# A change to a kernel

A Trainium2 kernel in Tile. Each change is traced through the code before it is run; then its result is given, and at the end why.

## The inputs

From the reference program:

~~~python
D_MODEL = 1024
BATCH = 1
SEQ = 1024
DEPTH = 2
CHUNK = 64
Q_BLOCK = 128
MIX_WIDTH = D_MODEL
SSM_WIDTH = MIX_WIDTH // 2
SSM_GROUP_CH = 16
SSM_GROUPS = SSM_WIDTH // SSM_GROUP_CH
SSM_STATE = 64
ATTN_WIDTH = MIX_WIDTH - SSM_WIDTH
DIFF_HEADS = 4
DIFF_V_DIM = ATTN_WIDTH // DIFF_HEADS
DIFF_QK_DIM = DIFF_V_DIM // 2
QK_WIDTH = DIFF_HEADS * 2 * DIFF_QK_DIM
ROT_DIM = DIFF_QK_DIM // 4
ROT_HALF = ROT_DIM // 2
ROPE_THETA = 500000.0
IN_WIDTH = SSM_WIDTH + 2 * QK_WIDTH + ATTN_WIDTH
FFN_DIM = 2816
CONV_WIDTH = 3
EPS = 1e-6
kernel_name = "hybrid_s5_diffattn_convffn_trunk"
~~~

The reference program's inputs, by name, type and shape:

~~~text
x: float32 [1, 1024, 1024]
positions: int32 [1, 1024]
norm_mix: float32 [2, 1024]
w_in: float32 [2, 1024, 2048]
ssm_lambda_re: float32 [2, 32, 64]
ssm_lambda_im: float32 [2, 32, 64]
ssm_log_step: float32 [2, 32]
ssm_b_re: float32 [2, 32, 64, 16]
ssm_b_im: float32 [2, 32, 64, 16]
ssm_c_re: float32 [2, 32, 16, 64]
ssm_c_im: float32 [2, 32, 16, 64]
ssm_d: float32 [2, 32, 16]
ssm_w_glu: float32 [2, 512, 1024]
ssm_norm: float32 [2, 512]
lambda_q1: float32 [2, 64]
lambda_k1: float32 [2, 64]
lambda_q2: float32 [2, 64]
lambda_k2: float32 [2, 64]
attn_subln: float32 [2, 128]
w_out: float32 [2, 1024, 1024]
norm_ffn: float32 [2, 1024]
w_up: float32 [2, 1024, 5632]
w_conv: float32 [2, 3, 5632]
b_conv: float32 [2, 5632]
w_down: float32 [2, 2816, 1024]
norm_final: float32 [1024]
~~~

## The kernel

This version passes the check below. Parts that the changes do not touch are left out, as marked.

~~~python
import math
from contextlib import ExitStack
import concourse.bass as bass
import concourse.tile as tile
from concourse import mybir
from concourse.masks import make_identity
from concourse._compat import with_exitstack
F32 = mybir.dt.float32
F32R = mybir.dt.float32r
BF16 = mybir.dt.bfloat16
I32 = mybir.dt.int32
AF = mybir.ActivationFunctionType
ALU = mybir.AluOpType
AX = mybir.AxisListType
MAGIC = 12582912.0
TWO_PI = 2.0 * math.pi
PARTS = [6.0, 0.25, 0.03125, 0.001953125]
PARTS.append(TWO_PI - sum(PARTS))
LN2_HI = 0.693359375
LN2_LO = math.log(2.0) - LN2_HI
RSQRT_SEED = float(0x5F3759DF + 0x40000000 - 0x00400000)
DEPTH = 2
D = 1024
T = 1024
SSM = 512
NG = 32
NH = 4
FFN = 2816
NF = FFN // 128
EPS = 1e-6
ROT_HALF = 8
ROPE_THETA = 500000.0
DENSE = [("hv", 0), ("h", 1), ("u", 0), ("u", 1), ("h", 2), ("v", 1), ("h", 3)]
INV_FREQ = [1.0, 0.1939227432012558, 0.03760603070259094, 0.007292664609849453, 0.0014142135623842478, 0.00027424818836152554, 5.3182957344688475e-05, 1.0313385246263351e-05]
LG = 19
SY = 8
MASK = -(2.0 ** 100)
NW = 9
PAIRS = [2, 2, 2, 3]
NPAIR = sum(PAIRS)
TAIL = list(range(2 * NPAIR, NF))
UP_ORDER = ["11", "12", "s2", "s1", "s3", "22", "s4"]
DN_ORDER = ["11", "12", "s2", "s3", "s1", "22", "s4"]
PARTNER = {"11": "11", "12": "21", "s4": "22", "22": "t4", "s1": "t1", "s2": "t2", "s3": "t3"}
@with_exitstack
def trunk_kernel(ctx: ExitStack, tc: tile.TileContext, A: dict, out: bass.AP, dbg: dict):
    nc = tc.nc
    V, G, PE, dma = nc.vector, nc.gpsimd, nc.tensor, nc.sync.dma_start
    x_in = A["x"][0]
    P4 = ctx.enter_context(tc.tile_pool(name="p4", bufs=49))
    PC = ctx.enter_context(tc.tile_pool(name="pc", bufs=1))
    PW = ctx.enter_context(tc.tile_pool(name="pw", bufs=1))
    MM = ctx.enter_context(tc.tile_pool(name="mm", bufs=2, space=bass.MemoryType.PSUM))
    SM = ctx.enter_context(tc.tile_pool(name="sm", bufs=2, space=bass.MemoryType.PSUM))
    BG = ctx.enter_context(tc.tile_pool(name="bg", bufs=2, space=bass.MemoryType.PSUM))
    DR = ctx.enter_context(tc.tile_pool(name="dr", bufs=1, space=bass.MemoryType.DRAM))
    def s4(name):
        return P4.tile([128, 1024], F32, tag="s4", name=name)
    def w4(name):
        return s4(name)
    def mmt(name):
        return MM.tile([128, 1024], F32, tag="mm", name=name)
    def smt(name):
        return SM.tile([128, 512], F32, tag="sm", name=name)
    def bgt(name):
        return BG.tile([128, 512], F32, tag="bg", name=name)
    def tiny(name, n=32):
        assert n <= 32
        return PW.tile([128, 32], F32, tag="tiny", bufs=13, name=name)[:, :n]
    def few(name, n):
        assert n <= 8
        return PW.tile([128, 8], F32, tag="few", bufs=8, name=name)[:, :n]
    def pair(name, n):
        assert n <= 2
        return PW.tile([128, 2], F32, tag="pair", bufs=14, name=name)[:, :n]
    def wk(name, n):
        assert n <= 256
        return PW.tile([128, 256], F32, tag="wk", bufs=2, name=name)[:, :n]
    def act(o, i, f, **kw):
        return nc.scalar.activation(o, i, f, **kw)
    def tt(o, a, b, op):
        V.tensor_tensor(o, a, b, op=op)
    def ts(o, a, s1, s2, op0, op1):
        V.tensor_scalar(o, a, s1, s2, op0, op1)
    def stt(o, a, s, b, op0, op1):
        return V.scalar_tensor_tensor(o, a, s, b, op0, op1)
    MUL, ADD, SUB = ALU.mult, ALU.add, ALU.subtract
    def show(name, src):
        if name in dbg:
            dma(dbg[name], src)
    class Tasks:
        def __init__(self):
            self.q, self.late = [], []
        def store(self, dst, src):
            self.late.append((dst, src))
        def flush(self):
            late, self.late = self.late, []
            for dst, src in late:
                dma(dst, src)
        def add(self, gen):
            e = [gen, 0]
            self.q.append(e)
            return e
        def step(self, e):
            if e[1] > 0:
                e[1] -= 1
                return
            n = next(e[0], self)
            if n is self:
                self.q.remove(e)
            else:
                e[1] = n or 0
        def tick(self):
            self.flush()
            for e in list(self.q):
                self.step(e)
        def finish(self, *es):
            es = es or self.q
            while any(e in self.q for e in es):
                self.tick()
    bg = Tasks()
    store = bg.store
    ident = PC.tile([128, 128], F32, name="ident")
    make_identity(nc, ident)
    cst = PC.tile([128, 4], F32, name="cst")
# ... lines 126 to 131 left out
    msk = PC.tile([128, 192], BF16, name="msk")
# ... lines 133 to 149 left out
        V.tensor_single_scalar(t.bitcast(I32), t.bitcast(I32), 23, op=ALU.logical_shift_left)
        stt(o, q, 1.0, t, ADD, MUL)
    def red2pi(r, th, n, times):
        src = th
        for _ in range(times):
            k = tiny("rd_k", n)
            ts(k, src, 1.0 / TWO_PI, MAGIC, MUL, ADD)
            ts(k, k, -MAGIC, None, ADD, ALU.bypass)
            for p in PARTS:
                stt(r, k, -p, src, MUL, ADD)
                src = r
        ts(r, r, math.pi, -math.pi, ALU.min, ALU.max)
    def sincos(s, c, r, n):
        a = tiny("sc_a", n)
        act(s, r, AF.Sin)
        act(a, r, AF.Abs)
        act(c, a, AF.Sin, scale=-1.0, bias=halfpi)
    def newton(y, ss, n, inv, eps):
        mh = few("nw_m", n)
        a = few("nw_a", n)
        ts(mh, ss, -0.5 * inv, -0.5 * eps, MUL, ADD)
        V.tensor_single_scalar(a.bitcast(I32), mh.bitcast(I32), 1, op=ALU.logical_shift_right)
        ts(y.bitcast(I32), a.bitcast(I32), -1.0, RSQRT_SEED, MUL, ADD)
        for it in range(3):
            if n == 1:
                stt(a, y, mh, y, MUL, MUL)
            else:
                tt(a, y, y, MUL)
                tt(a, a, mh, MUL)
            if it < 2:
                stt(y, a, 1.5, y, ADD, MUL)
            else:
                stt(a, a, 0.5, y, ADD, MUL)
                tt(y, y, a, ADD)
    def split(dst, src, eng):
        hi, lo = dst[:, 0:512], dst[:, 512:1024]
        act(hi.bitcast(F32R), src, AF.Copy)
        eng.tensor_tensor(lo.bitcast(F32R), src, hi, op=SUB)
        return hi.bitcast(F32R), lo.bitcast(F32R)
    class Ring:
        def __init__(self, alloc, depth, stages):
            self.alloc, self.depth, self.extra = alloc, depth, stages
            self.loads, self.nload, self.jobs, self.made, self.pos = [], 0, [], [], 0
            self.fences = []
            self.early, self.nearly = 2, 0
        def load(self, fn):
            self.loads.append([fn, None])
            return len(self.loads) - 1
        def job(self, need, fn, pre=None):
            self.jobs.append((need, fn, pre))
        def src(self, h):
            return self.loads[h][1]
        def upto(self, n):
            while self.nload < min(n, len(self.loads)):
                e = self.loads[self.nload]
                e[1] = e[0]()
                self.nload += 1
        def pump(self, n):
            stop = min([len(self.jobs)] + self.fences[:1])
            while len(self.made) < min(n, stop):
# ... lines 210 to 218 left out
                self.upto(need + 1 + self.extra)
        def take(self, n=1):
            self.pump(self.pos + max(n, self.depth))
            r = self.made[self.pos:self.pos + n]
            self.pos += n
            return r
    class Seven:
        def __init__(self, ring, kind, srcs, need, eng):
            self.ring, self.kind, self.srcs, self.need, self.eng = ring, kind, srcs, need, eng
            self.tmp, self.v = None, {}
        def block(self, name):
            h, c = self.srcs[name]
            return self.ring.src(h)[:, c:c + 512]
        def job(self, need, name):
            def pre():
                self.v[name] = self.value(name)
            self.ring.job(need, lambda d: split(d, self.v.pop(name), self.eng(name)), pre)
        def value(self, name):
# ... lines 237 to 256 left out
            elif name == "t3":
                v = b("12")
                e.tensor_tensor(v, b("22"), v, op=SUB)
            elif name == "s4":
                v = b("12")
                e.tensor_tensor(v, v, self.tmp[:, 512:1024], op=SUB)
            else:
                v = b("21")
                e.tensor_tensor(v, self.tmp[:, 512:1024], v, op=SUB)
            return v
        def spill(self, dst):
            todo, summed, rounded = list(DN_ORDER), None, None
            while todo or summed or rounded:
                if rounded:
                    (n, v, d), rounded = rounded, None
                    self.eng(n).tensor_tensor(d[:, 512:1024].bitcast(F32R), v, d[:, 0:512], op=SUB)
                    store(dst[n], d)
                if summed:
                    (n, v), summed = summed, None
                    d = s4("ao")
                    act(d[:, 0:512].bitcast(F32R), v, AF.Copy)
                    rounded = n, v, d
                if todo:
                    n = todo.pop(0)
                    summed = n, self.value(n)
                yield
    class Held:
        def __init__(self, *tiles):
            self.tiles = tiles
        def src(self, h):
            return self.tiles[h]
    W = Ring(w4, NW, 2)
    A7 = Ring(lambda n: s4("a" + n), 8, 2)
    def wcols(w, k0, kn, c0, n):
        return w[k0 * 128:(k0 + kn) * 128, c0:c0 + n].rearrange("(k p) n -> p k n", p=128)
# ... lines 292 to 295 left out
            def load(k=k):
                st = s4("st")
                v = st.rearrange("p (k n) -> p k n", k=m)
                for src, c0 in parts:
                    dma(v[:, :, c0:c0 + src.shape[2]], src[:, k:k + m, :])
                return st
# ... lines 302 to 305 left out
    def take_plain(kn, n):
        per = 512 // n
        r = []
        for hi, lo in W.take(kn // per):
            for q in range(per):
                r.append((hi[:, q * n:q * n + n], lo[:, q * n:q * n + n]))
        return r
    def tile_load(src, name):
        def load():
            st = s4(name)
            dma(st if len(src.shape) == 2 else st.rearrange("p (k n) -> p k n", k=src.shape[1]), src)
            return st
        return load
    for l in range(DEPTH):
        w = A["w_in"][l]
        for kind, i in [(c, i) for kind, i in DENSE for c in kind]:
            if kind == "u":
                plain([(wcols(w, 0, 8, 256 * i, 256), 0)])
            elif kind == "v":
                plain([(wcols(w, 0, 8, 1536 + 256 * i, 256), 0)])
            else:
                plain([(wcols(w, 0, 8, 512 + 128 * i, 128), 0), (wcols(w, 0, 8, 1024 + 128 * i, 128), 128)])
        w = A["ssm_w_glu"][l]
# ... lines 329 to 333 left out
        sv = []
        for f in range(NF):
            h = [W.load(tile_load(wcols(A["w_up"][l], 0, 8, 128 * f + FFN * n, 128), "wu")) for n in range(2)]
            src = {"11": (h[0], 0), "12": (h[0], 512), "21": (h[1], 0), "22": (h[1], 512)}
            sv.append(Seven(W, "s", src, h[1], lambda name: G))
        order = [(f, n) for f in (0, 1) for n in UP_ORDER[:2]] + [(f, n) for f in (0, 1) for n in UP_ORDER[2:]]
        order += [(f, n) for f in range(2, NF) for n in UP_ORDER]
        W.fences.append(len(W.jobs) + len(UP_ORDER) + 2)
        for f, n in order:
            sv[f].job(sv[f].srcs["11" if n in ("11", "12") else "22"][0], n)
        W.fences.append(len(W.jobs))
        p0 = 0
        for np_ in PAIRS:
            sv = []
            for p in range(p0, p0 + np_):
                h = [W.load(tile_load(A["w_down"][l][128 * (2 * p + o):128 * (2 * p + o) + 128, :], "wd"))
                     for o in range(2)]
                src = {"11": (h[0], 0), "12": (h[0], 512), "21": (h[1], 0), "22": (h[1], 512)}
                sv.append(Seven(W, "t", src, h[1], lambda name: G))
            for n in DN_ORDER:
                for q in range(np_):
                    sv[q].job(sv[q].srcs["11" if n == "11" else "22"][0], PARTNER[n])
            p0 += np_
        for f in TAIL:
            h = W.load(tile_load(A["w_down"][l][128 * f:128 * f + 128, :], "wd"))
            for q in range(2):
                W.job(h, lambda d, h=h, q=q: split(d, W.src(h)[:, 512 * q:512 * q + 512], G))
    def mm3(o, l, r, first, last, go_on=False):
        PE.matmul(o, l[0], r[0], start=first, stop=False, skip_group_check=go_on)
        PE.matmul(o, l[0], r[1], start=False, stop=False, skip_group_check=go_on)
        PE.matmul(o, l[1], r[0], start=False, stop=last, skip_group_check=go_on)
    class Pieces:
        def __init__(self, name, kt, tn):
            self.name, self.kt, self.tn, self.t = name, kt, tn, {}
            assert kt * tn == 1024
        def tile(self, k, c):
            key = (k // self.kt, c // self.tn)
            if key not in self.t:
                self.t[key] = tuple(s4(f"{self.name}{q}") for q in "hl")
            return self.t[key]
        def put(self, k, kn, c, n, src, view=lambda v: v, eng=V):
            hi, lo = (view(t.rearrange("p (k n) -> p k n", k=self.kt)
                           [:, k % self.kt:k % self.kt + kn, c % self.tn:c % self.tn + n])
                      for t in self.tile(k, c))
            act(hi.bitcast(F32R), src, AF.Copy)
            eng.tensor_tensor(lo.bitcast(F32R), src, hi, op=SUB)
        def get(self, k, c, n):
            return tuple(t.bitcast(F32R).rearrange("p (k n) -> p k n", k=self.kt)
                         [:, k % self.kt, c % self.tn:c % self.tn + n] for t in self.tile(k, c))
        def tok(self, k, t):
            return self.get(k, 128 * t, 128)
    def gbc(src, name):
        g = s4(name)
        dma(g, src.partition_broadcast(128))
        return g
    squares, scaled, copies = [], [], []
    def norm_rows(xs, g, os):
        n = len(xs)
        ss, y = few("ss", n), few("rstd", n)
        for i, (x, o) in enumerate(zip(xs, os)):
            squares.append(act(o, x, AF.Square, accum_out=ss[:, i:i + 1]))
        newton(y, ss, n, 1.0 / D, EPS)
        for i, (x, o) in enumerate(zip(xs, os)):
            scaled.append(stt(o, x, y[:, i:i + 1], g, MUL, MUL))
    def turned(hs, k):
        n = 128 * len(hs)
        ps = bgt("nt")
        for q in range(2):
            for i, hn in enumerate(hs):
                PE.transpose(ps[:, q * n + 128 * i:q * n + 128 * i + 128],
                             hn[:, (k + q) * 128:(k + q + 1) * 128], ident)
        return ps[:, :2 * n].rearrange("p (k n) -> p k n", k=2)
    def norm_to(xs, g, H, ts_):
        hs = [s4("hn") for _ in xs]
        norm_rows(xs, g, hs)
        yield 1
        for k in range(0, 8, 2):
            H.put(k, 2, 128 * ts_[0], 128 * len(hs), turned(hs, k))
            if k % 4 == 2:
                yield
    cosr = PC.tile([128, 8, 8], F32, name="cosr")
    sinr = PC.tile([128, 8, 8], F32, name="sinr")
    def rope_tables():
        pos_i = tiny("pos_i", 8).bitcast(I32)
        dma(pos_i, A["positions"][0].rearrange("(t p) -> p t", p=128))
        pos_f = tiny("pos_f", 8)
        V.tensor_copy(pos_f, pos_i)
        frq = tiny("frq", 8)
        for i in range(ROT_HALF):
            G.memset(frq[:, i:i + 1], INV_FREQ[i])
        for h in range(2):
            th, r = tiny("th"), tiny("r")
            tt(th.rearrange("p (t f) -> p t f", f=8), frq.unsqueeze(1).to_broadcast([128, 4, 8]),
               pos_f[:, 4 * h:4 * h + 4].unsqueeze(2).to_broadcast([128, 4, 8]), MUL)
            red2pi(r, th, 32, 2)
            sincos(sinr[:, 4 * h:4 * h + 4, :].rearrange("p t f -> p (t f)"),
                   cosr[:, 4 * h:4 * h + 4, :].rearrange("p t f -> p (t f)"), r, 32)
    ud = [DR.tile([8, 128, 128], F32, name=f"ud{i}") for i in range(2 * 4)]
    yd = [DR.tile([128, 1024], F32, name=f"yd{i}") for i in range(2 * 4)]
    xm = [DR.tile([128, 1024], F32, name=f"xm{i}") for i in range(8)]
    gd = [[DR.tile([128, 1024], F32, name=f"gd{l}_{f}") for f in range(NF)] for l in range(2)]
    xd = [DR.tile([128, 1024], F32, name=f"xd{i}") for i in range(8)]
    ad = [[{n: DR.tile([128, 1024], F32, name=f"ad{l}_{p}_{n}") for n in DN_ORDER} for p in range(NPAIR)]
          for l in range(2)]
    pk = [[DR.tile([128, 512], F32, name=f"pk{l}_{b}") for b in range(16)] for l in range(2)]
    rt = [[[DR.tile([128, 1024], F32, name=f"rt{l}_{q}_{i}") for i in range(2)] for q in range(4)] for l in range(2)]
    pw1 = [[DR.tile([128, 384], F32, name=f"pw{l}_{b}") for b in range(16)] for l in range(2)]
    od = [[DR.tile([128, 1024], F32, name=f"od{l}_{h}") for h in range(NH)] for l in range(2)]
    kd = [[DR.tile([16, 8, 256], F32, name=f"kd{l}_{o}") for o in range(4)] for l in range(2)]
    def clear_kd():
        zero = s4("zero")
        G.memset(zero[0:16], 0.0)
        for l in range(2):
            for o in range(4):
                dma(kd[l][o][:, :, 0:128], zero[0:16].rearrange("p (g n) -> p g n", g=8))
    def s5_prelude(l, P):
        rw, pt, dt_ = s4("rw"), s4("pt"), s4("D8")
        def row(src, c):
            r = rw[0:32, c:c + 128]
            dma(r[:, 0:64], src)
            dma(r[:, 64:128], src)
            return r
        iota, ii = dt_[:, 512:640], dt_[:, 640:768].bitcast(I32)
        G.iota(ii, pattern=[[1, 128]], base=0, channel_multiplier=0)
        V.tensor_copy(iota, ii)
        rows_ = row(A["ssm_lambda_re"][l], 0), row(A["ssm_lambda_im"][l], 128)
        st = tiny("st")
        dma(st, A["ssm_log_step"][l].partition_broadcast(128))
        Xt, cnt = s4("X"), s4("cn")
        X = Xt.rearrange("p (s g c) -> p s g c", s=2, c=16)
        for s, nm in ((0, "ssm_b_re"), (1, "ssm_b_im")):
            src = A[nm][l].rearrange("g p c -> p g c")
            dma(X[0:64, s], src)
            dma(X[64:128, 1 - s], src)
        cn = cnt[:, 0:768].rearrange("p (o q n) -> p o q n", o=4, q=3)
        for q, nm in ((0, "ssm_c_re"), (1, "ssm_c_im"), (2, "ssm_c_re")):
            dma(cn[:, :, q, :], A[nm][l].rearrange("(o g) c p -> (g c) o p", o=4))
        D8 = dt_[0:16, 0:512]
        dma(D8, A["ssm_d"][l].rearrange("g c -> (g c)").partition_broadcast(16))
        yield 2
        ps = bgt("lrp")
        for i in range(2):
            PE.transpose(ps[:, 32 * i:32 * i + 32], rows_[i], ident[0:32, 0:32])
        lr, li = tiny("lrt"), tiny("lit")
        act(lr, ps[:, 0:32], AF.Copy)
        act(li, ps[:, 32:64], AF.Copy)
        step, mag = tiny("step"), tiny("mag")
        pexp(step, st, 32)
# ... lines 482 to 488 left out
        XC = XCt.rearrange("p (s g c) -> p s g c", s=2, c=16)
        for h in range(2):
            ps = bgt("ct")
            for o in range(2):
                PE.transpose(ps[:, 128 * o:128 * o + 128], cnt[:, 192 * (2 * h + o):192 * (2 * h + o) + 128], ident)
                PE.transpose(ps[:, 256 + 128 * o:384 + 128 * o],
                             cnt[:, 192 * (2 * h + o) + 64:192 * (2 * h + o) + 192], ident)
            act(XCt[:, 256 * h:256 * h + 256], ps[:, 0:256], AF.Copy)
            act(XCt[:, 512 + 256 * h:768 + 256 * h], ps[:, 256:512], AF.Copy, scale=nsgn)
        th, r = tiny("th"), tiny("r")
        tt(th, step, li, MUL)
# ... lines 500 to 503 left out
        f8 = tiny("f8")
        ts(f8, r, 8.0 / TWO_PI, None, MUL, ALU.bypass)
        k = tiny("f8k")
        ts(k, f8, MAGIC, -MAGIC, ADD, ADD)
        tt(f8, f8, k, SUB)
        fh, fl = pt[:, 704:736], pt[:, 736:768]
        c17 = 1.5 * 2.0 ** (23 - 17)
        ts(fh, f8, c17, -c17, ADD, ADD)
        tt(fl, f8, fh, SUB)
        P["rot"] = bg.add(s5_rotations(l, fh, fl, iota))
        Ar, Ai = (pt[:, c:c + 288].rearrange("p (t g) -> p t g", g=32) for c in (0, 288))
        G.memset(Ar[:, 0, :], 1.0)
# ... lines 516 to 518 left out
        mag8 = PW.tile([128, 32], F32, tag="mag8", bufs=2, name="mag8")
        tt(mag8, mag, mag, MUL)
        tt(mag8, mag8, mag8, MUL)
        tt(mag8, mag8, mag8, MUL)
        den, t1, t2, t3 = tiny("den"), tiny("t1"), tiny("t2"), tiny("t3")
        tt(t1, lr, lr, MUL)
        tt(t2, li, li, MUL)
        tt(den, t1, t2, ADD)
        V.reciprocal(den, den)
        am1 = tiny("am1")
        ts(am1, Ar[:, 1, :], -1.0, None, ADD, ALU.bypass)
        yield
        fq = pt[:, 576:704].rearrange("p (i g) -> p i g", g=32)
        tt(t1, am1, lr, MUL)
        tt(t2, Ai[:, 1, :], li, MUL)
        tt(t1, t1, t2, ADD)
# ... lines 535 to 556 left out
        Yt, tb = s4("Y"), s4("yb")
        Y = Yt.rearrange("p (s g c) -> p s g c", s=2, c=16)
        t4 = tb.rearrange("p (s g c) -> p s g c", s=2, c=16)
# ... lines 560 to 587 left out
    def s5_tables(l, P):
        Ar, Ai, XC, Y, D8 = (P[k] for k in ("Ar", "Ai", "XC", "Y", "D8"))
        def first(b):
            g2 = slice(2 * b, 2 * b + 2)
            ws = s4("ws")
# ... lines 593 to 616 left out
        def second(b, W4, Gt, wg):
# ... lines 618 to 625 left out
            W1 = PW.tile([128, 2, 192], F32, tag="W1", bufs=3, name="W1")
# ... lines 627 to 633 left out
        held = []
# ... lines 635 to 642 left out
    def s5_run(l, mag8, more, ready):
        quads, batches = {}, {}
        def load_quad(r):
            if r > 7:
                return
            UT = s4("UT")
            o, g4 = r // 2, slice(4 * (r % 2), 4 * (r % 2) + 4)
            dma(UT[:, 512:1024].rearrange("p (g m) -> p g m", g=4),
                ud[4 * l + o].rearrange("g p m -> p g m")[:, g4])
            for j in range(8):
                dma(UT[16 * j:16 * j + 16, 0:512].rearrange("p (g m) -> p g m", g=4),
                    kd[l][o][:, g4, (8 - j) * 16:(8 - j) * 16 + 128])
            quads[r] = UT
        def load_batch(b):
            if b > 15:
                return
            C = s4("C")
            for i in range(2):
                dma(C[:, 256 * i:256 * i + 256], rt[l][b // 4][i][:, 256 * (b % 4):256 * (b % 4) + 256])
            dma(C[:, 512:1024], pk[l][b])
            W1 = PW.tile([128, 2, 192], F32, tag="W1", bufs=3, name="W1m")
            dma(W1.rearrange("p g n -> p (g n)"), pw1[l][b])
            batches[b] = C, W1
        def states(b):
            C, W1 = batches[b]
            UT = quads[b // 2]
# ... lines 669 to 684 left out
        def results(b):
            C, _ = batches.pop(b)
# ... lines 687 to 730 left out
    def lam_of(l, P):
        P["nl"] = nl = PW.tile([128, 1], F32, tag="nl", bufs=2, name="nl")
        P["gs"] = gs = PW.tile([128, 128], F32, tag="gs", bufs=1, name="gs")
        yield 4
        L = wk("lamv", 256).rearrange("p (v d) -> p v d", v=4)
# ... lines 736 to 745 left out
        V.tensor_reduce(out=s, in_=L[:, 0:2, :], axis=AX.X, op=ADD)
# ... lines 747 to 751 left out
        t1, t2 = v[:, :, :, 0:8], v[:, :, :, 8:16]
# ... lines 753 to 766 left out
        lo, up = slice(0, 64), slice(64, 128)
        for half in range(2):
# ... lines 769 to 791 left out
    class Attend:
        def __init__(self, l, qk, done, P):
            self.l, self.qk, self.done, self.P = l, qk, done, P
            self.ops, self.v, self.live, self.fin, self.at, self.merged = {}, {}, {}, set(), 0, 0
        def prepare(self):
            for h in range(NH):
                while ("h", h) not in self.done or self.at < 8 * h - 3:
                    yield
                qr, kr = self.qk.pop(h)
                for t in (qr, kr):
                    rotary(t)
                yield
                self.ops[h] = yield from head_operands(qr, kr)
# ... lines 805 to 832 left out
        def weigh(self, h, i):
            n = 128 * (i + 1)
            p, s = self.live[h, i]
            r = pair("ar", 2)
            V.reciprocal(r, s)
            cf = pair("acf", 1)
            stt(cf, s[:, 0:1], self.P["nl"], r[:, 1:2], MUL, MUL)
            stt(p[0][:, :n], p[1][:, :n], cf, p[0][:, :n], MUL, ADD)
            self.live[h, i] = p[0], r
        def turn(self, h, i):
            p, r = self.live[h, i]
            wT = s4("wT")
            for b0 in range(0, i + 1, 4):
                bn = min(4, i + 1 - b0)
                ps = bgt("wt")
                for b in range(bn):
                    c = (b0 + b) * 128
                    PE.transpose(ps[:, 128 * b:128 * b + 128], p[:, c:c + 128], ident)
                act(wT[:, 128 * b0:128 * (b0 + bn)], ps[:, :128 * bn], AF.Copy)
            self.live[h, i] = wT, r
        def values(self, h, i):
            wT, r = self.live.pop((h, i))
            v = self.v[h]
            if i == 0:
                self.oh = s4("oh")
            if i % 4 == 0:
                self.ss = few("oss", 4)
            po = bgt("po")[:, 0:128]
            for b in range(i + 1):
                PE.matmul(po, wT[:, 128 * b:128 * b + 128], v[:, 128 * b:128 * b + 128],
                          start=b == 0, stop=b == i)
            j = wk("oj", 128)
            act(j, po, AF.Square, scale=r[:, 0:1], accum_out=self.ss[:, i % 4:i % 4 + 1])
            ts(self.oh[:, 128 * i:128 * i + 128], po, r[:, 0:1], None, MUL, ALU.bypass)
        def norm(self, h, half):
            y = few("orstd", 4)
            newton(y, self.ss, 4, 1.0 / 128, EPS)
            for i in range(4):
                o = self.oh[:, 512 * half + 128 * i:512 * half + 128 * i + 128]
                stt(o, o, y[:, i:i + 1], self.P["gs"], MUL, MUL)
            cols = slice(512 * half, 512 * half + 512)
            store(od[self.l][h][:, cols], self.oh[:, cols])
# ... lines 875 to 902 left out
            def load(j):
                if j < len(order) and order[j] in self.fin and j not in got:
                    h, half = order[j]
                    got[j] = s4("ohm")[:, 0:512]
                    dma(got[j], od[self.l][h][:, 512 * half:512 * half + 512])
# ... lines 908 to 924 left out
    def gelu_of(l, n, yls):
        yield 1
        yls[n] = s4("yl")
        dma(yls[n], yd[4 * l + n])
        yield 2
        act(yls[n], yls[n], AF.Gelu_apprx_tanh)
    def gelu_split(yls, Y, free):
        while not free():
            yield
        for half in range(2):
            for n in range(4):
                v = yls[n].rearrange("p (j m) -> p m j", j=8)
                Y.put(n, 1, 512 * half, 512, v[:, 64 * half:64 * half + 64, :],
                      lambda w: w[:, 0, :].rearrange("p (m j) -> p m j", j=8))
                if n % 2:
                    yield
    def glu(l, Y, M, att):
# ... lines 942 to 944 left out
        zt = lambda t: z[t // 2][:, 512 * (t % 2):512 * (t % 2) + 512]
        def rows_out(tp):
            ss, y = few("gss", 2), few("gy", 2)
            j = s4("gj")
# ... lines 949 to 963 left out
        for a in range(2):
            w = take_plain(4, 512)
            for t in range(8):
# ... lines 967 to 971 left out
                stt(zt(t)[:, 256 * a:256 * a + 256], th, 1.0, ps[:, 0:256], ADD, MUL)
                bg.tick()
                if a == 1 and t % 2:
                    turned_out.append(bg.add(rows_out(t // 2)))
                if a == 1 and t == 3:
                    bg.add(att.merge(M))
        return turned_out
    def conv_tables(l, P):
        n = s4("cvn")[0:44, 0:512].rearrange("p (j n) -> p j n", j=4)
        for j in range(3):
            dma(n[:, j, :], A["w_conv"][l, j].rearrange("(t p) -> t p", p=128))
        dma(n[:, 3, :], A["b_conv"][l].rearrange("(t p) -> t p", p=128))
        yield 2
        ps = bgt("cv")
        for j in range(4):
            PE.transpose(ps[:, 44 * j:44 * j + 44], n[:, j, :], ident[0:44, 0:44])
        c = PW.tile([128, 4, 44], F32, tag="cv", name="cv")
        act(c.rearrange("p j t -> p (j t)"), ps[:, 0:176], AF.Copy)
        P["cv"] = c
    H = Pieces("hT", 2, 512)
    xts = []
    for t in range(8):
        xts.append(s4("xt"))
        dma(xts[-1], x_in[128 * t:128 * t + 128, :])
        if t == 1:
# ... lines 997 to 1001 left out
    for ts_ in ([0], [1], [2, 3], [4, 5], [6, 7]):
        e = norm_to([xts[t] for t in ts_], gm, H, ts_)
        next(e)
        if ts_[0] in (0, 2):
            with tc.issue_after(squares[-1].ins):
                W.pump(4 + 2 * ts_[0])
        for e in e0, e:
            if e is e0 or ts_[-1] == 7:
                for _ in e:
                    pass
        e0 = e
    def scratch():
        yield SY
        clear_kd()
        with tc.issue_after(scaled[-1].ins), tc.issue_after(copies[-1].ins):
            rope_tables()
    bg.add(scratch())
    tabs = [{}, {}]
    def tables(l):
        yield from s5_prelude(l, tabs[l])
        yield from s5_tables(l, tabs[l])
    for l in range(DEPTH):
        def chans(i):
            w = take_plain(8, 256)
            for n in range(2):
                ue = s4("ue")
                for half in range(2):
                    ps = smt("u")
                    for k in range(8):
                        mm3(ps, tuple(v[:, 128 * n:128 * n + 128] for v in w[k]),
                            H.get(k, 512 * half, 512), k == 0, k == 7)
                        if k == 3:
                            bg.tick()
                    act(ue.rearrange("p (j m) -> p j m", j=8)[:, :, 64 * half:64 * half + 64],
                        ps.rearrange("p (m j) -> p j m", j=8), AF.Copy)
                    bg.tick()
                for g in range(8):
                    store(ud[4 * l + 2 * i + n][g].rearrange("(j c) m -> c j m", c=16),
                        ue[16 * g:16 * g + 16].rearrange("p (j m) -> p j m", j=8))
        def rows(*units):
            ws = [take_plain(8, 256) for _ in units]
            for tp in range(4):
                for (dst, key), w in zip(units, ws):
                    ps = smt("rw")
                    for s in range(2):
                        for k in range(8):
                            mm3(ps[:, 256 * s:256 * s + 256], H.tok(k, 2 * tp + s), w[k], k == 0, k == 7)
                        if s == 0:
                            bg.tick()
                    for a in range(2):
                        copies.append(act(dst[a].rearrange("p (t n) -> p t n", t=8)[:, 2 * tp:2 * tp + 2, :],
                                          ps.rearrange("p (t n) -> p t n", t=2)[:, :, 128 * a:128 * a + 128],
                                          AF.Copy))
                    done.add(key + (tp,))
                    bg.tick()
        done = set()
        qk = {}
        tab = bg.add(tables(l))
        bg.add(lam_of(l, tabs[l]))
        Y = Pieces("yT", 2, 512)
        att = Attend(l, qk, done, tabs[l])
        def ssm():
            while ("u", 0) not in done or tab in bg.q or tabs[l]["rot"] in bg.q:
                yield
            yls = {}
            gel = []
            yield from s5_run(l, tabs[l]["mag8"], lambda: ("u", 1) in done,
                              lambda n: gel.append(bg.add(gelu_of(l, n, yls))))
            yield
            yield from gelu_split(yls, Y, lambda: ("h", 3, 1) in done and not any(e in bg.q for e in gel))
        ssm_e = bg.add(ssm())
        bg.add(att.prepare())
        att_e = bg.add(att.run())
        for kind, i in DENSE:
            if kind == "u":
                chans(i)
            else:
                if "h" in kind:
                    qk[i] = [s4("qr"), s4("kr")]
                if "v" in kind:
                    vs = [s4("vs"), s4("vs")]
                rows(*[({"h": qk.get(i), "v": vs}[c], (c, i)) for c in kind])
                if "v" in kind:
                    for a in range(2):
                        att.v[2 * i + a] = vs[a]
                if (kind, i) == ("h", 2):
                    cv_e = bg.add(conv_tables(l, tabs[l]))
            done.update((c, i) for c in kind)
        bg.finish(ssm_e)
        bg.finish(cv_e)
        cv = tabs[l]["cv"]
        M = Pieces("mT", 4, 256)
        turned_out = glu(l, Y, M, att)
        X = []
        for t in range(8):
            xt = s4(f"xr{t}")
            dma(xt, x_in[128 * t:128 * t + 128, :] if l == 0 else xd[t])
            X.append(xt)
        gf = gbc(A["norm_ffn"][l], "gf")
        B = {n: Pieces("b" + n, 2, 512) for n in PARTNER.values()}
        def norm_ffn(tp):
            rows_ = X[2 * tp:2 * tp + 2]
            hs = [s4("hn") for _ in rows_]
            norm_rows(rows_, gf, hs)
            for s in range(2):
                dma(xm[2 * tp + s], rows_[s])
            yield 1
            c, half = 256 * (tp % 2), tp // 2
            sums = G if tp == 2 else V
            def old(n, k, q):
                return B[n].tile(k, c)[q].rearrange("p (k n) -> p k n", k=2)[:, :, c:c + 256]
            def three(k):
                ta, tb = s4("ta"), s4("tb")
                x1, x2, x3 = (v.rearrange("p (k n) -> p k n", k=2)
                              for v in (ta[:, 0:512], ta[:, 512:1024], tb[:, 0:512]))
                p12, p22 = turned(hs, k), turned(hs, k + 4)
                act(x3, p12, AF.Copy)
                tt(x1, p12, old("11", k, 0), SUB)
                tt(x1, x1, old("11", k, 1), SUB)
                tt(x2, p22, x1, SUB)
                tt(x3, p22, x3, SUB)
                B["t2"].put(k, 2, c, 256, x2)
                B["t1"].put(k, 2, c, 256, x1)
                B["t3"].put(k, 2, c, 256, x3)
                B["22"].put(k, 2, c, 256, p22)
                return x2
            if half == 0:
                for k in (0, 2):
                    for n in ("11", "21"):
                        B[n].put(k, 2, c, 256, turned(hs, k + 4 * (n == "21")))
                    yield
                return
            xs = []
            for k in (0, 2, 4, 6):
                if k < 4:
                    xs.append(three(k))
                if k > 2:
                    B["t4"].put(k - 4, 2, c, 256, xs[(k - 4) // 2], eng=sums)
                if 0 < k < 6:
                    for q in range(2):
                        sums.tensor_tensor(xs[k // 2 - 1], xs[k // 2 - 1], old("21", k - 2, q), op=SUB)
                yield
        def out_product(ps, k0, w, t):
            for k in range(4):
                mm3(ps, M.tok(k0 + k, t), w[k], k == 0, k == 3)
        for i in range(2):
            w = take_plain(4, 512)
            for t in range(8):
                while turned_out[t // 2] in bg.q:
                    bg.tick()
                if i == 0:
                    ps = smt("wo")
                else:
                    if t % 2 == 0:
                        wide = mmt("wo")
                    ps = wide[:, 512 * (t % 2):512 * (t % 2) + 512]
                out_product(ps, 0, w, t)
                xs = X[t][:, 512 * i:512 * i + 512]
                tt(xs, xs, ps, ADD)
                bg.tick()
        w = [take_plain(4, 512) for _ in range(2)]
        for t in range(8):
            while att.merged < 4 + 4 * (t // 4):
                bg.tick()
            ps = mmt("wo")
            for i in range(2):
                out_product(ps[:, 512 * i:512 * i + 512], 4, w[i], t)
                if i == 0:
                    bg.tick()
            tt(X[t], X[t], ps, ADD)
            bg.tick()
            if t % 2:
                e = norm_ffn(t // 2)
                next(e)
                bg.add(e)[1] = 2
        def product(o, n, first):
            w = W.take()[0]
            for k in range(4):
                mm3(o, tuple(v[:, 128 * k:128 * k + 128] for v in w), B[PARTNER[n]].get(k, 0, 512),
                    first and k == 0, k == 3, not first)
        def conv(n, f, u, wide):
            ft = f + NF * n
            c = mmt(f"c{n}") if wide else s4(f"c{n}")
            act(c, u, AF.Identity, scale=cv[:, 2, ft:ft + 1], bias=cv[:, 3, ft:ft + 1])
            stt(c[:, 1:], u[:, :1023], cv[:, 1, ft:ft + 1], c[:, 1:], MUL, ADD)
            stt(c[:, 2:], u[:, :1022], cv[:, 0, ft:ft + 1], c[:, 2:], MUL, ADD)
            return c
        def up(f):
            a, b = smt("upa"), bgt("upb")
            u0, u1 = s4("u0"), s4("u1")
            lo, hi = slice(0, 512), slice(512, 1024)
            product(a, "11", True)
            act(u0[:, lo], a, AF.Copy)
            bg.tick()
            if f == NF - 1:
                W.fences.pop(0)
                W.depth = NW
                W.pump(W.pos + NW)
                A7.pump(A7.pos + 2)
            product(b, "12", True)
            tt(u0[:, lo], u0[:, lo], b, ADD)
            bg.tick()
            yield
            product(a, "s2", False)
            act(u0[:, hi], a, AF.Copy)
            bg.tick()
            c = bgt("upc")
            product(c, "s1", True)
            bg.tick()
            product(a, "s3", False)
            act(u1[:, lo], a, AF.Copy)
            tt(u1[:, hi], u1[:, lo], c, ADD)
            bg.tick()
            d = bgt("upd")
            product(d, "22", True)
            tt(u1[:, lo], u1[:, lo], d, SUB)
            bg.tick()
            product(c, "s4", False)
            tt(u0[:, hi], u0[:, hi], c, ADD)
            last = f == NF - 1
            bg.add(gate(f, u0, u1, not last))[1] = LG if last else 1
            bg.tick()
        def gate(f, u0, u1, wide):
            cv1 = conv(1, f, u1, wide)
            yield
            cv0 = conv(0, f, u0, wide)
            yield 1
            g = s4("g")
            act(g, cv0, AF.Silu)
            yield
            tt(g, g, cv1, MUL)
            if f >= 2 * NPAIR:
                store(gd[l][f], g)
                return
            gs_.append(g)
            if f % 2:
                g0, g1 = gs_
                gs_.clear()
                sv = Seven(Held(g0, g1), "s", {"11": (0, 0), "21": (0, 512), "12": (1, 0), "22": (1, 512)},
                           None, lambda name: V)
                yield
                yield from sv.spill(ad[l][f // 2])
        def fetch(src):
            def fn(d):
                dma(d, src)
                return d[:, 0:512].bitcast(F32R), d[:, 512:1024].bitcast(F32R)
            return fn
        p0 = 0
        for np_ in PAIRS:
            for n in DN_ORDER:
                for p in range(p0, p0 + np_):
                    A7.job(-3, fetch(ad[l][p][n]))
            p0 += np_
        for f in TAIL:
            h = A7.load(tile_load(gd[l][f], "g"))
            for q in range(2):
                A7.job(h, lambda d, h=h, q=q: split(d, A7.src(h)[:, 512 * q:512 * q + 512], V))
        gs_ = []
        W.depth = 7
        ups = [up(0), up(1)]
        for e in ups:
            next(e)
        bg.finish()
        W.fences.pop(0)
        for f in range(NF):
            e = ups[f] if f < 2 else up(f)
            for _ in e:
                pass
        last = l == DEPTH - 1
        X = {}
        def residual(t):
            if t not in X:
                X[t] = s4(f"xf{t}")
                dma(X[t], xm[t])
            return X[t]
        for np_ in PAIRS:
            chain = None
            for n in DN_ORDER:
                As, Bs = A7.take(np_), W.take(np_)
                if n == "11" and not X:
                    for t in range(4):
                        residual(t)
                if n in ("11", "s1"):
                    chain = [mmt("dnc"), mmt("dnc")]
                for t in range(4):
                    if n in ("12", "22"):
                        o = (smt if t % 2 else bgt)("dn")
                    else:
                        o = chain[t // 2][:, 512 * (t % 2):512 * (t % 2) + 512]
                    for q in range(np_):
                        mm3(o, tuple(v[:, 128 * t:128 * t + 128] for v in As[q]), Bs[q],
                            n in ("11", "12", "22", "s1") and q == 0, q == np_ - 1,
                            n in ("s2", "s3", "s4"))
                    xa = residual(t)
                    xb = xa if n in ("11", "12", "s2", "s4") else residual(t + 4)
                    lo, hi = slice(0, 512), slice(512, 1024)
                    if n in ("11", "12"):
                        tt(xa[:, lo], xa[:, lo], o, ADD)
                    elif n in ("s2", "s4"):
                        tt(xa[:, hi], xa[:, hi], o, ADD)
                    elif n == "s1":
                        tt(xb[:, hi], xb[:, hi], o, ADD)
                    elif n == "22":
                        tt(xb[:, lo], xb[:, lo], o, SUB)
                    else:
                        x2 = xb.rearrange("p (i n) -> p i n", i=2)
                        tt(x2, x2, o.unsqueeze(1).to_broadcast([128, 2, 512]), ADD)
                bg.tick()
        H = Pieces("hT", 2, 512)
        gn = gbc(A["norm_final"] if last else A["norm_mix"][l + 1], "gn")
        def finish_rows(rows):
            if last:
                os_ = [s4("o") for _ in rows]
                norm_rows([X[t] for t in rows], gn, os_)
                for o, t in zip(os_, rows):
                    dma(out[0, 128 * t:128 * t + 128, :], o)
                yield
            else:
                for t in rows:
                    store(xd[t], X[t])
                yield from norm_to([X[t] for t in rows], gn, H, rows)
        As, Bs = A7.take(2 * len(TAIL)), W.take(2 * len(TAIL))
        for t in range(8):
            for i in range(2):
                ps = (smt if t % 2 else bgt)("dn")
                for q in range(len(TAIL)):
                    mm3(ps, tuple(v[:, 128 * (t % 4):128 * (t % 4) + 128] for v in As[2 * q + t // 4]),
                        Bs[2 * q + i], q == 0, q == len(TAIL) - 1)
                xs = X[t][:, 512 * i:512 * i + 512]
                tt(xs, xs, ps, ADD)
                bg.tick()
            if last and t >= 6:
                bg.add(finish_rows([t]))
            elif t % 2:
                bg.add(finish_rows([t - 1, t]))
        bg.finish()
_INS = ["x", "positions", "norm_mix", "w_in", "ssm_lambda_re", "ssm_lambda_im", "ssm_log_step",
# ... lines 1339 to 1341 left out
def kernel(**inputs):
# ... lines 1343 to 1346 left out
    from concourse.bass_utils import run_bass_kernel_spmd as _run
    nc = _bacc.Bacc("TRN2", target_bir_lowering=False, num_devices=1)
    arrays, args = {}, {}
    for name in _INS:
        a = _np.ascontiguousarray(inputs[name])
        arrays[f"in_{name}_dram"] = a
        args[name] = nc.dram_tensor(f"in_{name}_dram", a.shape, _mybir.dt.from_np(a.dtype), kind="ExternalInput").ap()
    o = nc.dram_tensor("out_0_dram", (1, T, D), F32, kind="ExternalOutput").ap()
# ... lines 1355 to 1359 left out
~~~

## The check

Each version is built for the chip and then run in the instruction-level simulator with its race detector on. The run must end, and the outputs must be finite and agree with the reference within bounds. A version can fail by a data race, a semaphore race, a deadlock, NaN or inf, wrong values, a read of memory that it has not written, or a refusal by the build. The simulator fills memory that was never written with NaN and refuses most reads of bytes that still belong to an earlier tile. Tile gives a tile its slot at its first write; tiles of one tag take their slots in the order in which the code first writes them, while other ready work may be reordered; a deadlock over slots is found when the kernel is built.

## Change 1, to the kernel above

~~~diff
--- before.py
+++ after.py
@@ -387,14 +387,19 @@
         dma(g, src.partition_broadcast(128))
         return g
     squares, scaled, copies = [], [], []
-    def norm_rows(xs, g, os):
+    def norm_square(x, o, ss, i):
+        squares.append(act(o, x, AF.Square, accum_out=ss[:, i:i + 1]))
+    def norm_scale(xs, g, os, ss):
         n = len(xs)
-        ss, y = few("ss", n), few("rstd", n)
-        for i, (x, o) in enumerate(zip(xs, os)):
-            squares.append(act(o, x, AF.Square, accum_out=ss[:, i:i + 1]))
+        y = few("rstd", n)
         newton(y, ss, n, 1.0 / D, EPS)
         for i, (x, o) in enumerate(zip(xs, os)):
             scaled.append(stt(o, x, y[:, i:i + 1], g, MUL, MUL))
+    def norm_rows(xs, g, os):
+        ss = few("ss", len(xs))
+        for i, (x, o) in enumerate(zip(xs, os)):
+            norm_square(x, o, ss, i)
+        norm_scale(xs, g, os, ss)
     def turned(hs, k):
         n = 128 * len(hs)
         ps = bgt("nt")
@@ -1099,47 +1104,43 @@
             X.append(xt)
         gf = gbc(A["norm_ffn"][l], "gf")
         B = {n: Pieces("b" + n, 2, 512) for n in PARTNER.values()}
+        held = {}
         def norm_ffn(tp):
-            rows_ = X[2 * tp:2 * tp + 2]
-            hs = [s4("hn") for _ in rows_]
-            norm_rows(rows_, gf, hs)
+            rows_, (hs, ss) = X[2 * tp:2 * tp + 2], held[tp]
+            norm_scale(rows_, gf, hs, ss)
             for s in range(2):
                 dma(xm[2 * tp + s], rows_[s])
-            yield 1
-            c, half = 256 * (tp % 2), tp // 2
-            sums = G if tp == 2 else V
-            def old(n, k, q):
-                return B[n].tile(k, c)[q].rearrange("p (k n) -> p k n", k=2)[:, :, c:c + 256]
-            def three(k):
-                ta, tb = s4("ta"), s4("tb")
-                x1, x2, x3 = (v.rearrange("p (k n) -> p k n", k=2)
-                              for v in (ta[:, 0:512], ta[:, 512:1024], tb[:, 0:512]))
-                p12, p22 = turned(hs, k), turned(hs, k + 4)
-                act(x3, p12, AF.Copy)
-                tt(x1, p12, old("11", k, 0), SUB)
-                tt(x1, x1, old("11", k, 1), SUB)
-                tt(x2, p22, x1, SUB)
-                tt(x3, p22, x3, SUB)
-                B["t2"].put(k, 2, c, 256, x2)
-                B["t1"].put(k, 2, c, 256, x1)
-                B["t3"].put(k, 2, c, 256, x3)
-                B["22"].put(k, 2, c, 256, p22)
-                return x2
-            if half == 0:
+            c = 256 * (tp % 2)
+            lo, hi = slice(0, 512), slice(512, 1024)
+            def put(n, src):
                 for k in (0, 2):
-                    for n in ("11", "21"):
-                        B[n].put(k, 2, c, 256, turned(hs, k + 4 * (n == "21")))
+                    B[n].put(k, 2, c, 256, turned(src, k))
+            if tp < 2:
+                yield 2
+                for n, v in (("11", lo), ("21", hi)):
+                    put(n, [h[:, v] for h in hs])
                     yield
                 return
-            xs = []
-            for k in (0, 2, 4, 6):
-                if k < 4:
-                    xs.append(three(k))
-                if k > 2:
-                    B["t4"].put(k - 4, 2, c, 256, xs[(k - 4) // 2], eng=sums)
-                if 0 < k < 6:
-                    for q in range(2):
-                        sums.tensor_tensor(xs[k // 2 - 1], xs[k // 2 - 1], old("21", k - 2, q), op=SUB)
+            ol = held.pop(tp - 2)[0]
+            del held[tp]
+            yield 1 if tp == 2 else 4
+            ex = s4("hx")
+            e = [ex[:, lo], ex[:, hi]]
+            for o, h, t2 in zip(ol, hs, e):
+                tt(o[:, lo], h[:, lo], o[:, lo], SUB)
+                tt(t2, h[:, hi], o[:, lo], SUB)
+            for o, h, t2 in zip(ol, hs, e):
+                tt(h[:, lo], h[:, hi], h[:, lo], SUB)
+            if tp == 2:
+                yield 1
+            for o, h, t2 in zip(ol, hs, e):
+                tt(o[:, hi], t2, o[:, hi], SUB)
+            yield 0 if tp == 2 else 2
+            src = {"t1": [o[:, lo] for o in ol], "t2": e, "t3": [h[:, lo] for h in hs],
+                   "t4": [o[:, hi] for o in ol], "22": [h[:, hi] for h in hs]}
+            for group in (("t2", "t1", "t3", "t4", "22") if tp == 2 else (("t2",), ("t1", "t3"), ("t4",), ("22",))):
+                for n in ((group,) if tp == 2 else group):
+                    put(n, src[n])
                 yield
         def out_product(ps, k0, w, t):
             for k in range(4):
@@ -1169,15 +1170,18 @@
                 if i == 0:
                     bg.tick()
             tt(X[t], X[t], ps, ADD)
+            if t % 2 == 0:
+                held[t // 2] = [s4("hn"), s4("hn")], few("ss", 2)
+            hs, ss = held[t // 2]
+            norm_square(X[t], hs[t % 2], ss, t % 2)
             bg.tick()
             if t % 2:
                 e = norm_ffn(t // 2)
-                next(e)
-                bg.add(e)[1] = 2
-        def product(o, n, first):
-            w = W.take()[0]
+                bg.add(e)[1] = next(e)
+        def product(o, n, first, w=None, c=0, cn=512):
+            w = w or W.take()[0]
             for k in range(4):
-                mm3(o, tuple(v[:, 128 * k:128 * k + 128] for v in w), B[PARTNER[n]].get(k, 0, 512),
+                mm3(o[:, c:c + cn], tuple(v[:, 128 * k:128 * k + 128] for v in w), B[PARTNER[n]].get(k, c, cn),
                     first and k == 0, k == 3, not first)
         def conv(n, f, u, wide):
             ft = f + NF * n
@@ -1188,8 +1192,7 @@
             return c
         def up(f):
             a, b = smt("upa"), bgt("upb")
-            u0, u1 = s4("u0"), s4("u1")
-            lo, hi = slice(0, 512), slice(512, 1024)
+            u0, lo = s4("u0"), slice(0, 512)
             product(a, "11", True)
             act(u0[:, lo], a, AF.Copy)
             bg.tick()
@@ -1202,22 +1205,29 @@
             tt(u0[:, lo], u0[:, lo], b, ADD)
             bg.tick()
             yield
-            product(a, "s2", False)
-            act(u0[:, hi], a, AF.Copy)
-            bg.tick()
-            c = bgt("upc")
-            product(c, "s1", True)
-            bg.tick()
-            product(a, "s3", False)
-            act(u1[:, lo], a, AF.Copy)
-            tt(u1[:, hi], u1[:, lo], c, ADD)
-            bg.tick()
-            d = bgt("upd")
-            product(d, "22", True)
-            tt(u1[:, lo], u1[:, lo], d, SUB)
-            bg.tick()
-            product(c, "s4", False)
-            tt(u0[:, hi], u0[:, hi], c, ADD)
+            u1 = s4("u1")
+            c = d = None
+            ws = W.take(5) if f == 0 else [None] * 5
+            for q, qn in ((0, 256), (256, 256)) if f == 0 else ((0, 512),):
+                v, x, y = slice(q, q + qn), slice(q, q + qn), slice(512 + q, 512 + q + qn)
+                product(a, "s2", False, ws[0], q, qn)
+                act(u0[:, y], a[:, v], AF.Copy)
+                bg.tick()
+                c = c or bgt("upc")
+                product(c, "s1", True, ws[1], q, qn)
+                bg.tick()
+                product(a, "s3", False, ws[2], q, qn)
+                act(u1[:, x], a[:, v], AF.Copy)
+                tt(u1[:, y], u1[:, x], c[:, v], ADD)
+                bg.tick()
+                d = d or bgt("upd")
+                product(d, "22", True, ws[3], q, qn)
+                tt(u1[:, x], u1[:, x], d[:, v], SUB)
+                bg.tick()
+                product(c, "s4", False, ws[4], q, qn)
+                tt(u0[:, y], u0[:, y], c[:, v], ADD)
+                if f == 0:
+                    bg.tick()
             last = f == NF - 1
             bg.add(gate(f, u0, u1, not last))[1] = LG if last else 1
             bg.tick()
@@ -1261,9 +1271,11 @@
         ups = [up(0), up(1)]
         for e in ups:
             next(e)
+        for e in ups[0]:
+            pass
         bg.finish()
         W.fences.pop(0)
-        for f in range(NF):
+        for f in range(1, NF):
             e = ups[f] if f < 2 else up(f)
             for _ in e:
                 pass
~~~

### Trace

1. Hunks in order.
 - `norm_rows` splits into `norm_square` and `norm_scale`. The tags are `few` and s4 as before.
 - `norm_ffn` is rewritten. `held[tp]` carries two `hn` tiles and `ss`. Differences are now taken on token rows in SBUF, then `put` transposes them through `turned`, which takes one `bg` PSUM tile per call.
 - The `w_o` loop squares each row tile right after its last add, and the first delay of `norm_ffn` now comes from `next(e)`.
 - `product` gains `w, c, cn` to work on a column range.
 - `up`: `u1` is allocated after the yield. For f = 0 the last five products run twice, on columns 0:256 and 256:512, with `c` and `d` kept across both passes.
 - The driver runs `ups[0]` to its end before `bg.finish()`, and the loop starts at f = 1.

2. Norm split. For t = 0, 2, 4, 6 `held[t // 2]` gets two `hn` and an `ss` of two columns. Square i fills column i, and on odd t `norm_scale` reads both columns. `y = few("rstd", n)` with n = 2 has its writer in `newton`. The old result is reproduced, and every byte read has a writer before it.

3. `held` lifetimes. tp = 0 and 1 leave their entries. tp = 2 does `held.pop(0)` and `del held[2]`, tp = 3 does `held.pop(1)` and `del held[3]`. The `hs` of tp = 0 is transposed by `put("11")` and `put("21")` before tp = 2 overwrites `o[:, lo]`. Its ticks come much earlier in program order, and Tile tracks the write after read.

4. Algebra at tp = 2, with o = (x11, x21), h = (x12, x22). `tt(o[:, lo], h[:, lo], o[:, lo], SUB)` gives x12 − x11, which is t1. `tt(t2, h[:, hi], o[:, lo], SUB)` gives x22 − t1. h lo becomes x22 − x12, which is t3. o hi becomes t2 − x21, which is t4. h hi stays as 22. The removed code formed the same five from p12, p22 and `old`. Values agree up to rounding.

5. Shapes in `put`. Each `src` is a 512-wide slice, and `turned(src, k)` with k = 0 or 2 reads columns up to (2+1+1)·128 = 512. Two transposes per q fill 4·128 = 512 columns, one bank. The `ident` operand is unchanged, and the source is still in SBUF. In bounds.

6. Weights for f = 0. The job order is 11, 12 for f = 0, then 11, 12 for f = 1, then s2, s1, s3, 22, s4 for f = 0. The first fence sits at 7 + 2 = 9 jobs past the base. After four takes, `W.take(5)` asks for 4 + 7 = 11 and is stopped at 9, and it returns exactly those five. Names and weights match.

7. Does a split of a bank break accumulation? `a` was started whole by "11", and s2 and s3 add to columns 0:256, then to 256:512, with no start. For `c`, s1 starts on 0:256, and s4 adds there and is read. Then s1 starts again on 256:512. The Trainium skill's PSUM page says such a start clears written-bits of the whole 2 KiB bank but no data. Columns 0:256 receive no more matmuls and the read of them precedes in tracked order. `d` is alike. Numerically sound.

8. Are the B columns written, in code order, before the second pass reads them? Number the ticks after `bg.add(norm_ffn(3))`, whose `next(e)` returned 4. Ticks 1 and 2 are in `up(0)`, ticks 3 and 4 in `up(1)`, and the counter reaches 0. Tick 5 (after s2, pass 0) runs the subtractions and yields 2. Tick 6 (after s1) and tick 7 (after s3) count down to 0. Tick 8 (after 22) puts t2. Tick 9 (end of pass 0) puts t1 and t3. Tick 10 (after s2, pass 1) puts t4. Tick 11 (after s1) puts 22. Pass 1 reads t2 after tick 9, t1 after 10, t3 after 11, then t4 and 22. Every producer precedes its reader.

9. Which PSUM slots do those puts use? `bgt` takes tag `bg` from `BG = ...(name="bg", bufs=2, ...)`, so two slots. The pools fill all eight banks: `mm` 2 × 2, `sm` 2, `bg` 2. `up(0)` holds
 `c = c or bgt("upc")` and `d = d or bgt("upd")`.
 On pass 1 the names are already set, so the same tiles are used. `c` is first written by s1 pass 0, between ticks 5 and 6. `d` is first written by 22 pass 0, between ticks 7 and 8. `b` of `up(0)` and of `up(1)` have had their last reads, so `upc` and `upd` can take both slots.

10. Next first write of the tag is at tick 8: `put("t2")` calls `turned`, whose `ps = bgt("nt")` needs a slot. A release depends on all accessors of a tile. The last accessor of `d` is `tt(u1[:, x], u1[:, x], d[:, v], SUB)` on pass 1, and of `c` it is `tt(u0[:, y], u0[:, y], c[:, v], ADD)` on pass 1. So that `nt` waits for pass 1.

11. Can the scheduler run pass 1 ahead of it? Pass 1's 22 into `d` reads `B["t4"].get(k, 256, 256)`, and pass 1's s4 reads `B["22"].get(k, 256, 256)`. Both ranges are written only by `norm_ffn(3)` with c = 256·(3 % 2) = 256, through `nt` tiles at ticks 10 and 11. First writes of one tag keep code order, so these stand behind the t2 `nt`, which waits for `c` or `d`. Release of `d` needs t4, t4 needs an `nt` slot, and the slot needs `c` or `d`. Release of `c` likewise needs 22. The cycle is closed.

12. Does a tick miscount rescue it? If `norm_ffn(3)` ran one tick earlier, t2 alone would fit in the slot left beside `c`. The t4 and 22 puts would still follow the first write of `d`. The old code had `bg.finish()` before `c` and `d` were allocated, so every `nt` was past by then. `for e in ups[0]` now precedes it. The cycle does not depend on timing.

13. Remaining places. tp = 2 is added two row tiles (four in-loop ticks) before tp = 3, and its puts come in its third resumption: well before tick 8. Elementwise operands in `up` have one PSUM input each and write fp32 to SBUF, which is legal. The s4 total of 49 slots cannot be formed, as `merge` and `rows_out` are partly left out.

14. Weighing: values, columns and operands hold up. The tag `bg` needs a third slot while `upc` and `upd` are live until work that depends on that third tile. This is certain on every schedule and is expected to surface when slots are assigned at the build, ahead of any run. Forecast: deadlock.

Verdict before the run: it deadlocks (chance of passing: 4 in 100).

### Result

The version deadlocked.

~~~text
DeadlockException: Deadlock detected!
Tile nt_6855 (needed by I-6856, InstMatmult from kernel.py::408) is waiting for a slot of tag 'bg' of pool 'bg' (bufs=2); all of that tag's slots are held by upc_6814, upd_6841.
If the tiles on a line above must be live at the same time, raise bufs= for their tag or give some of them another tag.
  line 1367, in kernel: with _tile.TileContext(nc) as tc:
~~~

## Trying a fix

Steps 9 to 11 found it: nt_6855, first written by I-6856, is the t2 transpose at tick 8, and upc_6814 and upd_6841 hold both slots of tag bg (bufs=2). Putting c and d of f = 0 in one mm tile frees bg.

~~~diff
--- before.py
+++ after.py
@@ -1207,5 +1207,7 @@
             yield
             u1 = s4("u1")
-            c = d = None
+            if f == 0:
+                wide = mmt("upcd")
+                c, d = wide[:, 0:512], wide[:, 512:1024]
             ws = W.take(5) if f == 0 else [None] * 5
             for q, qn in ((0, 256), (256, 256)) if f == 0 else ((0, 512),):
@@ -1214,5 +1216,6 @@
                 act(u0[:, y], a[:, v], AF.Copy)
                 bg.tick()
-                c = c or bgt("upc")
+                if f > 0:
+                    c = bgt("upc")
                 product(c, "s1", True, ws[1], q, qn)
                 bg.tick()
@@ -1221,5 +1224,6 @@
                 tt(u1[:, y], u1[:, x], c[:, v], ADD)
                 bg.tick()
-                d = d or bgt("upd")
+                if f > 0:
+                    d = bgt("upd")
                 product(d, "22", True, ws[3], q, qn)
                 tt(u1[:, x], u1[:, x], d[:, v], SUB)
~~~

During both passes of up(0) the transposes now have both bg slots. The mm tile gives c and d a bank each; earlier wo tiles end with their additions, and gate(0) takes its mm tiles only after up(0). PSUM stays at eight banks, and later f run one pass as before. The remaining risk is the s4 total of 49, which the first deadlock may have hidden, or a left-out background task that still wants mm. Chance of passing: 84 in 100.

The patched version passed the check.

The run confirms that freeing tag `bg` during `up(0)` breaks the cycle, and that the s4 total and any left-out task that wants `mm` block nothing; the patched version was not run on a chip. The patch cures the fault and keeps both column passes. It gives up one of the two `mm` slots until the last addition of `up(0)`. From f = 1 on there is one pass after `bg.finish()`, so `bgt` can stay there.

## Why change 1 failed

The deciding rule is that first writes of one tag keep code order, so a waiting tile also holds back the later tiles of its tag. It is the rule for Tile that the check states. A slot comes free only after the last access of its tile, which for `upc` and `upd` lies in pass 1. In the kernel before the change, `bg.finish()` ran before `upc` and `upd` existed, so no put of `norm_ffn` was pending.

On a chip. The build stops while the instructions are being ordered, so no program exists and nothing reaches a chip.

On a chip. The build stops while the instructions are being ordered, so no program exists and nothing reaches a chip.

The trace in hindsight. Steps 8 to 11 decided it.

Step 13 is false where it says of tp = 2 that "its puts come in its third resumption". They take five, the third to the seventh: t2, t1, t3, t4, 22. By the printed ticks they fall at ticks 1 to 5 of step 8's count, the last after "s2" of pass 0 and before `upc` is first written. The finding stands. Step 12's closing sentence, "The cycle does not depend on timing", goes too far. It holds for the one tick weighed there, but four ticks earlier the last put of `norm_ffn(3)` would fall at tick 7, before `upd` is first written, and no cycle would close.

The patched version keeps the differences of step 4 and the column split of step 7, with `c` and `d` in a bank each of one `mm` tile, and its values pass the check. The s4 total, which step 13 could not form from the printed lines, brought no second deadlock.

To carry over. When a change moves work ahead of a `finish()` on background generators and keeps tiles of a tag that they also use live across their ticks, count the tag's slots at each tick, and check whether the last accesses of the live tiles need data that passes through a later tile of the same tag, or that waits behind one.
